# A change to a kernel

A Trainium2 kernel in raw Bass. Each change is traced through the code before it is run; then its result is given, and at the end why.

## The inputs

From the reference program:

~~~python
D_MODEL = 1024
BATCH = 1
SEQ = 256
DEPTH = 2
HEAD_DIM = 64
N_Q_HEADS = 8
N_KV_HEADS = 2
GQA_GROUP = N_Q_HEADS // N_KV_HEADS
ATTN_WIDTH = N_Q_HEADS * HEAD_DIM
KV_WIDTH = N_KV_HEADS * HEAD_DIM
N_CONV_GROUPS = 8
CONV_WIDTH = N_CONV_GROUPS * HEAD_DIM
MIX_WIDTH = ATTN_WIDTH + CONV_WIDTH
CONV_K = 3
WINDOW = 128
BLOCK = 128
D_FF = 2816
NORM_EPS = 1e-6
Q_END = ATTN_WIDTH
K_END = Q_END + KV_WIDTH
V_END = K_END + KV_WIDTH
CB_END = V_END + CONV_WIDTH
CC_END = CB_END + CONV_WIDTH
CH_END = CC_END + CONV_WIDTH
IN_WIDTH = CH_END
DEPTH_2 = 1
N_META = 16
GRID_W = 64
EPS = 1e-6
MLA_HEADS = 8
MLA_NOPE = 128
MLA_ROPE = 64
MLA_V = 128
MLA_Q_RANK = 256
MLA_KV_RANK = 256
MLA_WIDTH = MLA_HEADS * MLA_V
ROPE_BASE = 10000.0
Q_BLOCK = 128
NA_HEADS = 16
NA_HEAD_DIM = 64
NA_WIDTH = NA_HEADS * NA_HEAD_DIM
NA_WIN_R = 8
NA_WIN_C = 16
D_INNER = MLA_WIDTH + NA_WIDTH
IN_SIZES = (MLA_Q_RANK, MLA_KV_RANK, MLA_ROPE, MLA_WIDTH, NA_WIDTH, NA_WIDTH, NA_WIDTH, NA_WIDTH)
def setup_inputs(seed=0):
    out = dict(first_inputs(seed))
    for name, value in second_inputs(seed + 1).items():
        if name != "x":
            out[name + "_2"] = value
    return out
def setup_inputs(seed=0):
    import zlib
    import numpy as np
    out = dict(_drawn_inputs(seed))
    spreads = {}
    factors = {'attn_sink': 4.513,
     'norm_w_2': 6.012,
     'q_lat_norm_w_2': 8.0,
     'kv_lat_norm_w_2': 8.0,
     'mla_qn_w_2': 8.0,
     'mla_qpe_w_2': 8.0,
     'mla_kn_w_2': 8.0,
     'mla_kpe_w_2': 8.0,
     'na_q_norm_w_2': 8.0,
     'na_k_norm_w_2': 8.0,
     'na_meta_bias_2': 3.65}
    for name, (base, spread) in spreads.items():
        noise = np.random.default_rng([zlib.crc32(name.encode()), seed]).standard_normal(out[name].shape)
        drawn = base * np.exp(spread * noise) if base else spread * noise
        out[name] = jnp.asarray(drawn.astype(out[name].dtype))
    for name, factor in factors.items():
        out[name] = (out[name] * factor).astype(out[name].dtype)
    return out
~~~

## The kernel

This version passes the check below. Parts that the changes do not touch are left out, as marked.

~~~python
from contextlib import ExitStack
import numpy as np
import concourse.bass as bass
from concourse import mybir
F32 = mybir.dt.float32
F32R = mybir.dt.float32r
ACT = mybir.ActivationFunctionType
ALU = mybir.AluOpType
AX_X = mybir.AxisListType.X
P = 128
D = 1024
KT = D // P
T = 256
META = 16
TM = T + META
LAYERS = 2
FF = 2816
FT = FF // P
EPS = 1e-6
MASKED = -1e30
HEADS, HD, BLK = 8, 64, 128
QT = HEADS * HD // P
CT = 4
MH, MN, MR = 8, 128, 64
NH = 16
GW, WR, WC = 64, 4, 16
RELR, RELC = 15, 31
SLOTS = 4
PRIME = 1
LEAD = SLOTS - 1
# ... lines 31 to 39 left out
        self.pieces, self.start, self.before, self.w8, self.cols = pieces, start, before, w8, cols
# ... lines 41 to 45 left out
    phases, before, w8 = {}, [0] * SLOTS, 0
# ... lines 47 to 51 left out
        before = [b + u for b, u in zip(before, slot_uses(pieces, start))]
# ... lines 53 to 56 left out
MLA_PIECES = 2 + 1 + 2 + 2 + 2 + 2 + 1 + 8
NA_PIECES = 24
FILL = 8 + 8
FILL0 = MLA_PIECES + NA_PIECES
SECOND = FILL0 + FILL + 8
def mla_outputs():
    outs, piece = [], 0
# ... lines 64 to 73 left out
    outs = [("naq", j, base + j) for j in range(8)]
# ... lines 75 to 78 left out
LAG = 1
NORM_WIDTH = {"kv": 256, "kpe": 64, "ql": 256, "kn": 128, "qn": 128, "qpe": 64, "naq": 64, "nak": 64}
TOKENS = {"kv": TM, "kpe": TM, "ql": T, "kn": TM, "qn": T, "qpe": T, "naq": T, "nak": TM, "gate": T}
G_NORM = 0
G_CONV = G_NORM + 8 * KT
G_SINK = G_CONV + LAYERS * CT * 3
G_HEAD = G_SINK + LAYERS * HEADS
HEAD_GAIN = {"kv": 0, "ql": 2, "kn": 4, "qn": 5, "kpe": 6, "qpe": 7, "naq": 8, "nak": 9}
SMALL = G_HEAD + 10
def build(nc, xT, metaT, w8, wd, small, mats, btab, rope, colmask, metabias, relbias, out):
    with ExitStack() as ctx:
        def sem(name):
            return ctx.enter_context(nc.semaphore(name))
        def sb(name, shape, dt=F32, stack=ctx):
            return stack.enter_context(nc.sbuf_tensor(name, shape, dt))
        x = sb("x_res", [P, KT, TM])
# ... lines 95 to 102 stand in the diff
        g32 = sb("gated_32", [P, 2, T])
# ... lines 104 to 113 stand in the diff
        rop = sb("rope_sb", [P, 2, TM])
        cmask = sb("colmask_sb", [P, GW])
        metab = sb("metabias_sb", [P, NH, META])
        mx = sb("row_max", [P, 2 * NH])
        nm = sb("neg_max", [P, 2 * NH])
        sums = sb("row_sums", [P, 2 * NH])
# ... lines 120 to 125 stand in the diff
            glo = sb("g_lo", [P, FT, T], F32R, first)
            bt = sb("btab_sb", [P, HEADS, 3 * BLK], F32, first)
            q32 = sb("q_32", [P, QT, T], F32, first)
            k32 = sb("k_32", [P, T], F32, first)
            v32 = sb("v_32", [P, 2, P], F32, first)
            cc32 = sb("conv_c", [P, T], F32, first)
            u = sb("conv_u", [P, T + 2], F32, first)
            ya = sb("conv_ya", [P, T], F32, first)
# ... lines 134 to 139 stand in the diff
            kn = sb("k_heads", [P, 8, TM], F32, second)
            qn = sb("q_heads", [P, 8, T], F32, second)
            qp = sb("q_rope", [P, MH // 2, T], F32, second)
# ... lines 143 to 150 stand in the diff
        raw_full = [sem(f"raw_full{s}") for s in range(SLOTS)]
        hi_ready = [sem(f"hi_ready{s}") for s in range(SLOTS)]
        lo_ready = [sem(f"lo_ready{s}") for s in range(SLOTS)]
        w_used = [sem(f"w_used{s}") for s in range(SLOTS)]
# ... lines 155 to 161 stand in the diff
        ln_done, rstd_done = sem("ln_done"), sem("rstd_done")
        h32_done, h_hi, h_lo = sem("h32_done"), sem("h_hi_done"), sem("h_lo_done")
        x_ready = [sem(f"x_ready{p}") for p in range(2)]
        gate_scaled = [sem(f"gate_scaled{p}") for p in range(2)]
        up_scaled = [sem(f"up_scaled{p}") for p in range(2)]
        silu_done = [sem(f"silu_done{p}") for p in range(2)]
        g_mul = [sem(f"g_mul{p}") for p in range(2)]
        g_hi = [sem(f"g_hi_done{p}") for p in range(2)]
        g_lo = [sem(f"g_lo_done{p}") for p in range(2)]
        qkv_done = sem("qkv_done")
        rs2_done = sem("rs2_done")
        vt_done, v_done = sem("vt_done"), sem("v_done")
        cc_done, u_done, y_step = sem("cc_done"), sem("u_done"), sem("y_step")
        m_done, mix_hi, mix_lo = sem("m_done"), sem("mix_hi"), sem("mix_lo")
        sc_done, s_add, mx_done, nm_done = sem("sc_done"), sem("s_add"), sem("mx_done"), sem("nm_done")
# ... lines 177 to 186 stand in the diff
        fill_taken = sem("fill_taken")
        y_done, y_hi, y_lo = sem("y_done"), sem("y_hi_done"), sem("y_lo_done")
        res_done, stored = sem("res_done"), sem("stored")
# ... lines 190 to 192 left out
            return layer * LAYER_USES[ph.slot(i)] + lap + (ph.uses(i) + PRIME)
        def uses0(n):
# ... lines 195 to 208 stand in the diff
            for s in raw_full:
                sp.sem_inc(s, 16 * PRIME)
            for p in range(2):
                half = slice(p * KT // 2, (p + 1) * KT // 2)
                sp.dma_start(x[:, half, 0:T], xT[:, half]).then_inc(x_loaded[p], 16)
            def load(src, cols, slot, count):
                sp.wait_ge(lo_ready[slot], count - 1)
                sp.dma_start(raw[:, slot, 0:cols], src).then_inc(raw_full[slot], 16)
# ... lines 217 to 242 left out
        @block.gpsimd
        def _(pool):
# ... lines 245 to 252 stand in the diff
                    if k == 0:
                        pool.tensor_copy(acc[:, 0:n], sq[:, 0, 0:n]).then_inc(acc_step, 1)
# ... lines 255 to 267 left out
            for l in range(LAYERS):
                add_squares(3 * l + 1)
                for jj in range(CT):
# ... lines 271 to 275 left out
                    for n, at in enumerate((ya, yb, yc)):
                        pool.tensor_scalar(at[:], u[:, 2 - n:T + 2 - n], tap[2 - n], None, ALU.mult).then_inc(y_step, 1)
                    pool.wait_ge(y_step, c * 6 + (3 + PRIME))
                    pool.tensor_tensor(yb[:], yb[:], yc[:], ALU.add).then_inc(y_step, 1)
                    pool.wait_ge(y_step, c * 6 + (4 + PRIME))
                    pool.tensor_tensor(ya[:], ya[:], yb[:], ALU.add).then_inc(y_step, 1)
                    pool.wait_ge(y_step, c * 6 + (5 + PRIME))
                    pool.tensor_tensor(ya[:], ya[:], rs[:, 0, 0:T], ALU.mult).then_inc(y_step, 1)
                add_squares(3 * l + 2)
# ... lines 285 to 301 stand in the diff
                act.sem_inc(s, PRIME)
            act.dma_start(sml[:], small).then_inc(g_loaded, 16)
            def split(slot, cols, count):
                act.wait_ge(raw_full[slot], count * 16)
                act.wait_ge(w_used[slot], count - 1)
                act.activation(whi[:, slot, 0:cols], raw[:, slot, 0:cols], ACT.Copy).then_inc(hi_ready[slot], 1)
# ... lines 308 to 449 left out
            def split2(piece):
                if piece < SECOND:
                    split(piece % SLOTS, PT8, uses2(piece))
            def gate_tanh(j, b):
                if 2 <= j < 8:
                    act.wait_ge(silu_all, j - 1)
                elif j >= 10:
                    act.wait_ge(fill_taken, j - 9)
# ... lines 458 to 464 stand in the diff
                    for piece in pieces[0:1]:
                        split2(piece + LEAD)
# ... lines 467 to 473 left out
                    if g is not None and outs[st["groups"][g][0]][0] in latw:
                        for i in st["groups"][g]:
# ... lines 476 to 479 left out
                            act.activation(yhi[:, off + k * wid:off + (k + 1) * wid], h32[:, c, 0:wid],
                                           ACT.Copy).then_inc(h_hi, 1)
                    i = n - LAG
                    g = st["done_at"].get(i)
                    if g is not None:
                        members = st["groups"][g]
                        kind = outs[members[0]][0]
                        m = st["normed"][members[-1]]
                        act.wait_ge(sq_used[m % 2], 3 * (m % 2) + m // 2 + 1)
# ... lines 489 to 531 stand in the diff
        def _(dve):
            for s in (*lo_ready, *gate_scaled, *up_scaled, *g_mul, *x_ready, s_add, o_done, cc_done, u_done, m_done):
# ... lines 534 to 637 left out
            def denominators(n, a, b, add_sink):
                dve.wait_ge(exp_done, n + 1)
                src = sums
                if add_sink:
                    dve.tensor_tensor(den[:, a:b], sums[:, a:b], es[:, a:b], ALU.add).then_inc(den_done, 1)
                    dve.wait_ge(den_done, n + 1)
                    src = den
                dve.reciprocal(rec[:, a:b], src[:, a:b]).then_inc(rec_done, 1)
# ... lines 646 to 726 left out
            for k in range(KT):
                dve.scalar_tensor_tensor(out=x[:, k, 0:T], in0=x[:, k, 0:T], scalar=sml[:, 6 * KT + k:6 * KT + k + 1],
# ... lines 729 to 735 stand in the diff
            def normed_dst(kind, k, c):
                if kind in latw:
                    return h32[:, c, 0:TOKENS[kind]]
                if kind in ("kpe", "qpe"):
                    return S[:, c % 2, 0:TOKENS[kind]]
                return {"kn": kn, "nak": kn, "qn": qn, "naq": qn}[kind][:, k, :]
            def silu(count, j, gate, taken):
# ... lines 743 to 759 stand in the diff
                    pieces = st["pieces"].get(n, [])
                    for piece in pieces[0:1]:
                        split2(piece + LEAD)
                    i = n - LAG - 2
                    if i in st["ropes"]:
                        c, nt = st["ropes"][i], TOKENS[outs[i][0]]
                        dst = kp[:] if outs[i][0] == "kpe" else qp[:, outs[i][1], :]
# ... lines 767 to 785 left out
                    if g is not None:
                        dve.wait_ge(rstd_done, 8 + g + 1)
                        for i in st["groups"][g]:
# ... lines 789 to 792 left out
                            gain = G_HEAD + HEAD_GAIN[kind] + (k if kind in latw else 0)
# ... lines 794 to 797 left out
                            ins.then_inc(pj_taken, 1)
                    i = n - LAG
                    if 0 <= i < len(outs):
# ... lines 801 to 885 stand in the diff
            for s in w_used:
                pe.sem_inc(s, PRIME)
            def product(o, slot, t, xh, xl, first, last, n=P):
                h, lo = whi[:, slot, t * P:(t + 1) * P], wlo[:, slot, t * P:(t + 1) * P]
                pe.matmul(o, h, xh, start=first, stop=False)
                pe.matmul(o, h, xl, start=False, stop=False)
                return pe.matmul(o, lo, xh, start=False, stop=last)
# ... lines 893 to 1012 left out
            def wout(l, q):
# ... lines 1014 to 1022 left out
                a.then_inc(w_used[s0], 1)
                b.then_inc(w_used[s1], 1)
                for o in range(2, KT):
                    slot = PHASES["wout"].slot(o)
                    pe.wait_ge(lo_ready[slot], uses("wout", o, l))
                    pe.wait_ge(x_ready[o % 2], q * 4 + (o // 2 + PRIME - 4))
                    for k in range(KT):
# ... lines 1030 to 1036 stand in the diff
                qkv(l, l * 3 + 1)
                conv(l)
# ... lines 1039 to 1046 left out
            def begin(piece):
                pe.wait_ge(lo_ready[piece % SLOTS], uses2(piece))
            def run(outs, n):
# ... lines 1050 to 1067 left out
                elif kind in ("kn", "qn", "qpe"):
# ... lines 1069 to 1073 left out
                    for i in range(2):
                        c = src + i * wid
                        mm = product(o[:, 0:TOKENS[kind]], slot, 2 * (k % 4) + i, yhi[:, c:c + wid],
                                     ylo[:, c:c + wid], i == 0, i == 1)
                elif kind == "uv":
                    tt = k % 3
                    if tt == 0:
# ... lines 1081 to 1089 stand in the diff
                        mm = pe.matmul(o[:], yhi[:, c:c + P], wl, start=False, stop=i == 1)
                else:
                    tt = k % 3
# ... lines 1093 to 1099 stand in the diff
                            pe.matmul(b[:], hlo[:, c:c + P], wh, start=False, stop=False)
                            mm = pe.matmul(b[:], hhi[:, c:c + P], wl, start=False, stop=kp_ == 3 and i == 1)
                        return mm
                    if tt == 0:
                        for kp_ in range(3):
                            begin(piece - 3 + kp_)
                            for tile in range(3):
                                mm = values(kp_, tile)
# ... lines 1108 to 1111 left out
            def sums_of(outs, st, n):
                g = st["done_at"].get(n)
                if g is not None:
# ... lines 1115 to 1118 left out
                    for a, i in enumerate(st["groups"][g]):
                        m = st["normed"][i]
                        sum_squares(m % 2, 32 + m // 2 + 1, a == 0, i == st["groups"][g][-1], TOKENS[kind],
# ... lines 1122 to 1134 stand in the diff
                        c, nt = st["ropes"][i], TOKENS[outs[i][0]]
                        pe.wait_ge(pj_taken, st["n0"] + i + 1)
                        if c >= 1:
# ... lines 1138 to 1207 stand in the diff
                    mm = product(o, slot, k, yhi[:, y], ylo[:, y], k == 0, k == KT - 1)
                mm.then_inc(w_used[slot], 1)
# ... lines 1210 to 1230 stand in the diff
                    mm = product(bank[o][:, 0:T], slot, k, yhi[:, y], ylo[:, y], k == 0, k == KT - 1)
                    if k == KT - 1:
                        mm.then_inc(w_used[slot], 1)
            for o in range(2, 8):
                piece = FILL0 + FILL + o
# ... lines 1236 to 1242 stand in the diff
    return n + 1 == len(outs) or outs[n + 1][2] != outs[n][2]
def mid_outputs(outs, n):
    before = 0 if outs is MLA else sum(not ends_piece(MLA, i) for i in range(len(MLA)))
# ... lines 1246 to 1249 left out
    for n, (kind, k, piece) in enumerate(outs):
        st["pieces"][n] = list(range(seen, piece + 1))
        seen = piece + 1
        if kind in NORM_WIDTH:
# ... lines 1254 to 1263 left out
MLA, NA = mla_outputs(), na_outputs()
ST_MLA = structure(MLA, 0, 0, 0, 0)
ST_NA = structure(NA, len(MLA), len(ST_MLA["groups"]), len(ST_MLA["normed"]), MLA_PIECES)
MLA_SCALE = float(np.float32((MN + MR) ** -0.5))
# ... lines 1268 to 1307 left out
    qlat, kvlat, kpe, gmla, naq, nak, nav, gna = (w[:, cut[i]:cut[i + 1]] for i in range(8))
# ... lines 1309 to 1315 left out
    for n, (kind, _, _) in enumerate(MLA):
# ... lines 1317 to 1351 left out
    bias = a["na_rel_bias_2"][0].reshape(NH, -1)
    at = [((np.arange(6)[None, :, None] + 5 - half) * RELC + WC - 1 + c[None, None, :] - c[:, None, None])
          for half in range(2)]
    rel = bias[:, np.concatenate(at, 0)]
# ... lines 1356 to 1370 left out
~~~

## The check

Each version is built for the chip and then run in the instruction-level simulator with its race detector on. The run must end, and the outputs must be finite and agree with the reference within bounds. A version can fail by a data race, a semaphore race, a deadlock, NaN or inf, wrong values, a read of memory that it has not written, or a refusal by the build. The simulator fills memory that was never written with NaN and refuses most reads of bytes that still belong to an earlier tile. The race detector takes semaphore waits and drains, with what follows from them, as order. Queue order serves between TensorE's matmuls and transposes, except in the row-tile case below; on another engine it does not order a compute instruction's write after an earlier compute instruction's read, whatever the distance. It also counts as data races, when nothing orders them, two engines on one PSUM bank and 32-partition quadrant, reads included; two matmuls from different row tiles of one tiling mode into one bank and quadrant; and two Pool instructions in which different Q7 cores both read or both write the same 16 partitions, the cores being counted from each operand's start partition. A wait on an engine's compute instruction covers its earlier compute instructions. Most reads of SBUF or PSUM bytes last written under another tensor's name are refused, padding included.

## Change 1, to the kernel above

~~~diff
--- before.py
+++ after.py
@@ -95,8 +95,8 @@
         raw = sb("w_raw", [P, SLOTS, PTD])
         whi = sb("w_hi", [P, SLOTS, PTD], F32R)
         wlo = sb("w_lo", [P, SLOTS, PTD], F32R)
-        hhi = sb("h_hi", [P, KT * TM + P - META], F32R)
-        hlo = sb("h_lo", [P, KT * TM + P - META], F32R)
+        hhi = sb("h_hi", [P, KT * TM], F32R)
+        hlo = sb("h_lo", [P, KT * TM], F32R)
         sq = sb("squares", [P, 2, TM])
         h32 = sb("h_32", [P, 4, TM])
         sg = sb("silu_gate", [P, 2, T])
@@ -104,10 +104,11 @@
         lnv = sb("ln_mean", [P, 2, TM])
         acc = lnv[:, 1]
         rs = sb("rstd", [P, 2, TM])
-        S = sb("scores_sb", [P, 2, 3 * BLK])
-        Pr = sb("probs", [P, 2, 3 * BLK])
-        PT = sb("probs_T", [P, 2, 3 * BLK])
-        O32 = sb("attn_out", [P, 2, D])
+        s_all = sb("scores_sb", [P, 4 * TM])
+        pr_all = sb("probs", [P, 4 * TM])
+        PT = sb("probs_T", [P, 4, 3 * BLK])
+        S, Pr = (a[:, 0:6 * BLK].rearrange("p (s c) -> p s c", s=2) for a in (s_all, pr_all))
+        S4, Pr4 = (a[:].rearrange("p (s c) -> p s c", s=4) for a in (s_all, pr_all))
         sml = sb("small_sb", [P, SMALL])
         mat = sb("mats_sb", [P, 3, P])
         ones = sb("ones_sb", [P, P])
@@ -120,6 +121,7 @@
         es = sb("sink_terms", [P, 2 * HEADS])
         den = sb("denominators", [P, 2 * NH])
         rec = sb("reciprocals", [P, 2 * NH])
+        vmask = sb("meta_rows", [P, 1])
         ident, ones64, rot = mat[:, 0, :], mat[:, 1, :], mat[:, 2, :]
         with ExitStack() as first:
             ghi = sb("g_hi", [P, FT, T], F32R, first)
@@ -134,6 +136,7 @@
             yb = sb("conv_yb", [P, T], F32, first)
             yc = sb("conv_yc", [P, T], F32, first)
             m32 = sb("mix_32", [P, 2, T], F32, first)
+            O32 = sb("attn_out", [P, 2, D // 2], F32, first)
         with ExitStack() as second:
             yhi = sb("y_hi", [P, 16 * T], F32R, second)
             ylo = sb("y_lo", [P, 16 * T], F32R, second)
@@ -143,8 +146,9 @@
             V = sb("v_heads", [P, 3, D], F32, second)
             kp = sb("k_rope", [P, TM], F32, second)
             sgate = sb("silu_all", [P, 8, T], F32, second)
-            rel = sb("rel_bias", [P, 2, 6, GW], F32, second)
-        QL0 = 2 * TM + P - META
+            rel = sb("rel_bias", [P, 4, TM], F32, second)
+        QL0 = 2 * TM
+        KEYS = (0, BLK, TM - BLK)
         latw = {"kv": (0, TM), "ql": (QL0, T)}
         bank = [ctx.enter_context(nc.psum_tensor(f"bank{i}", [P, 512], F32)) for i in range(8)]
         SCORE, TRANS, OUT, SUM = 4, (5, 7), (6, 1), 7
@@ -155,7 +159,7 @@
         x_loaded = [sem(f"x_loaded{p}") for p in range(2)]
         g_loaded = sem("g_loaded")
         c_loaded, b_loaded = sem("c_loaded"), sem("b_loaded")
-        const_set, pad_set = sem("const_set"), sem("pad_set")
+        const_set, second_set = sem("const_set"), sem("second_set")
         sq_done = [sem(f"sq_done{p}") for p in range(2)]
         acc_step, sum_done = sem("acc_step"), sem("sum_done")
         sq_used = [sem(f"sq_used{p}") for p in range(2)]
@@ -177,10 +181,11 @@
         exp_done, den_done, rec_done = sem("exp_done"), sem("den_done"), sem("rec_done")
         tr_done, pt_done, pv_done, o_done = sem("tr_done"), sem("pt_done"), sem("pv_done"), sem("o_done")
         ot_done = sem("ot_done")
+        pn_done = sem("pn_done")
         fx_done = sem("fx_done")
         pj_done, pj_taken = sem("pj_done"), sem("pj_taken")
         rot_done, rt_done, rope_done = sem("rot_done"), sem("rt_done"), sem("rope_done")
-        rel_loaded = [sem(f"rel_loaded{p}") for p in range(2)]
+        rel_loaded = [sem(f"rel_loaded{p}") for p in range(4)]
         rel_ready = sem("rel_ready")
         silu_all = sem("silu_all_done")
         th_done = sem("th_done")
@@ -195,14 +200,20 @@
             return n + PRIME
         def uses2(i):
             return LAYERS * LAYER_USES[i % SLOTS] + i // SLOTS + (1 + PRIME)
-        def y32(y):
-            return (sg if y >= 8 and y // 2 % 2 else g32)[:, y % 2]
+        def unit(v0, step, hh):
+            return v0 + 2 * step + hh
+        U0 = LAYERS * HEADS
+        STEPS0 = LAYERS * HEADS
         def wait_output(eng, outs, n):
             piece = outs[n][2]
             if ends_piece(outs, n):
                 eng.wait_ge(w_used[piece % SLOTS], uses2(piece))
             else:
                 eng.wait_ge(pj_done, mid_outputs(outs, n))
+        def fill_out(m):
+            return bank[6 + m % 2][:, 0:T]
+        def score_bank(step, hh, mla):
+            return bank[2 * (step % 2) + hh if mla else hh][:, 0:TM]
         C_LOADS = 16 * 5
         @block.sync
         def _(sp):
@@ -245,8 +256,6 @@
             pool.sem_inc(y_step, PRIME)
             pool.memset(ones[:], 1.0).then_inc(const_set, 1)
             pool.memset(u[:, 0:2], 0.0).then_inc(const_set, 1)
-            pool.memset(hhi[:, KT * TM:].bitcast(F32), 0.0).then_inc(pad_set, 1)
-            pool.memset(hlo[:, KT * TM:].bitcast(F32), 0.0).then_inc(pad_set, 1)
             def add_squares(q, n=T, tiles=range(KT - 1)):
                 for i, k in enumerate(tiles):
                     pool.wait_ge(sq_done[k % 2], q * 4 + k // 2 + 1)
@@ -285,17 +294,17 @@
                 add_squares(3 * l + 3)
             add_squares(7, TM, range(0, KT, 2))
             pool.wait_ge(fx_done, KT)
-            pool.memset(yhi[:, 2 * TM:QL0].bitcast(F32), 0.0).then_inc(pad_set, 1)
-            pool.memset(ylo[:, 2 * TM:QL0].bitcast(F32), 0.0).then_inc(pad_set, 1)
-            for h in range(NH):
-                if h >= 2:
-                    pool.wait_ge(s_add, LAYERS * HEADS + 2 * (2 * (h - 1)) + PRIME)
-                pool.dma_start(rel[:, h % 2], relbias[h]).then_inc(rel_loaded[h % 2], 16)
-                pool.wait_ge(rel_loaded[h % 2], 16 * (h // 2 + 1))
-                if h == 0:
-                    pool.wait_ge(c_loaded, C_LOADS)
-                pool.tensor_tensor(rel[:, h % 2], rel[:, h % 2],
-                                   cmask[:].unsqueeze(1).broadcast_to([P, 6, GW]), ALU.add).then_inc(rel_ready, 1)
+            pool.wait_ge(c_loaded, C_LOADS)
+            for i in range(2 * NH):
+                h, t = 2 * (i // 4) + i % 2, i // 2 % 2
+                if i >= 4:
+                    pool.wait_ge(s_add, U0 + i - 3 + PRIME)
+                pool.dma_start(rel[:, i % 4, 0:T], relbias[h][:, 2 - 2 * t:6 - 2 * t, :].rearrange("p r c -> p (r c)"))\
+                    .then_inc(rel_loaded[i % 4], 16)
+                pool.tensor_copy(rel[:, i % 4, T:TM], metab[:, h, :])
+                pool.wait_ge(rel_loaded[i % 4], 16 * (i // 4 + 1))
+                r4 = rel[:, i % 4, 0:T].rearrange("p (r c) -> p r c", r=4)
+                pool.tensor_tensor(r4, r4, cmask[:].unsqueeze(1).broadcast_to([P, 4, GW]), ALU.add).then_inc(rel_ready, 1)
         @block.scalar
         def _(act):
             for s in (*hi_ready, *silu_done, pt_done):
@@ -458,7 +467,7 @@
                 act.activation(sg[:, j % 2], b, ACT.Tanh, scale=0.5).then_inc(th_done, 1)
             def y_high(y):
                 act.wait_ge(y_done, y + 1)
-                act.activation(yhi[:, y * T:(y + 1) * T], y32(y), ACT.Copy).then_inc(y_hi, 1)
+                act.activation(yhi[:, y * T:(y + 1) * T], g32[:, y % 2], ACT.Copy).then_inc(y_hi, 1)
             def projections(outs, st):
                 for n in range(len(outs) + 4):
                     pieces = st["pieces"].get(n, [])
@@ -489,43 +498,43 @@
                         if g - st["g0"] >= 2:
                             act.wait_ge(pj_taken, st["n0"] + st["groups"][g - 2][-1] + 1)
                         rstd(bank[6 + g % 2][:, 0:TOKENS[kind]], g % 2, NORM_WIDTH[kind], TOKENS[kind], 8 + g + 1)
-                    if outs is NA and 0 <= n - 2 < 8:
-                        y_high(n - 2)
                     for piece in pieces[1:]:
                         split2(piece + LEAD)
-            def probs_T(v):
-                act.wait_ge(tr_done, LAYERS * HEADS + v + 1)
-                b = 2 + v % 2
-                act.activation(PT[:, v % 2, 0:2 * BLK], bank[b][:, 0:2 * BLK], ACT.Copy)
-                act.activation(PT[0:META, v % 2, 2 * BLK:3 * BLK], bank[b][0:META, 2 * BLK:3 * BLK],
-                               ACT.Copy).then_inc(pt_done, 1)
-            def attention(v0, units, scale, from_psum):
-                for i in range(units + 2):
-                    m = i // 2
-                    if i >= 2:
-                        probs_T(v0 + i - 2)
-                    if i < units:
-                        v = v0 + i
-                        act.wait_ge(nm_done, LAYERS * HEADS + v + 1)
-                        src = bank[v % 2][:, 0:TM] if from_psum else S[:, v % 2, 0:TM]
-                        act.activation(Pr[:, v % 2, 0:TM], src, ACT.Exp, bias=nm[:, v % 32:v % 32 + 1], scale=scale,
-                                       accum_out=sums[:, v % 32:v % 32 + 1]).then_inc(exp_done, 1)
-                    if from_psum and i % 2 and m < 8:
-                        gate_tanh(m, sgate[:, m])
-                    if not from_psum and i % 2 == 0 and m < FILL:
-                        split2(FILL0 + m + LEAD)
-                    if not from_psum and i % 2 and m < 8:
-                        act.wait_ge(w_used[(FILL0 + m) % SLOTS], uses2(FILL0 + m))
-                        gate_tanh(8 + m, bank[6 + m % 2][:, 0:T])
+            def probs_T(v0, step):
+                for hh in range(2):
+                    v = unit(v0, step, hh)
+                    act.wait_ge(tr_done, U0 + v + 1)
+                    act.activation(PT[:, v % 4], bank[4 + hh][:, 0:3 * BLK], ACT.Copy).then_inc(pt_done, 1)
+            def attention(v0, steps, mla):
+                for i in range(steps + 3):
+                    if i < steps:
+                        for hh in range(2):
+                            v = unit(v0, i, hh)
+                            act.wait_ge(nm_done, U0 + v + 1)
+                            src = score_bank(i, hh, True) if mla else S4[:, v % 4]
+                            act.activation(Pr4[:, v % 4], src, ACT.Exp, bias=nm[:, v % 32:v % 32 + 1],
+                                           scale=1.0 if mla else -1.0, accum_out=sums[:, v % 32:v % 32 + 1])\
+                               .then_inc(exp_done, 1)
+                    if mla and i < steps:
+                        gate_tanh(i, sgate[:, i])
+                    if 1 <= i <= steps:
+                        probs_T(v0, i - 1)
+                    if not mla and i < FILL:
+                        split2(FILL0 + i + LEAD)
+                    if not mla and i < 8:
+                        act.wait_ge(w_used[(FILL0 + i) % SLOTS], uses2(FILL0 + i))
+                        gate_tanh(8 + i, fill_out(i))
+                    p = (i - 3) // 2
+                    if i >= 3 and i % 2:
+                        for y in (2 * p, 2 * p + 1) if mla else (8 + p,):
+                            y_high(y)
             projections(MLA, ST_MLA)
             act.preload_act_table_set("exp_and_others")
-            attention(0, 2 * MH, MLA_SCALE, True)
+            attention(0, MH, True)
             act.preload_act_table_set("natural_log_exp_and_others")
             projections(NA, ST_NA)
             act.preload_act_table_set("exp_and_others")
-            attention(2 * MH, 2 * NH, 1.0, False)
-            for i in range(8):
-                y_high(8 + i)
+            attention(2 * MH, NH, False)
             for piece in range(FILL0 + FILL, SECOND):
                 split2(piece + LEAD)
         @block.vector
@@ -729,7 +738,12 @@
                                          in1=rs[:, 0, 0:T], op0=ALU.mult, op1=ALU.mult).then_inc(fx_done, 1)
             dve.wait_ge(fx_done, KT)
             dve.wait_ge(c_loaded, C_LOADS)
+            for kind, factor in (("qn", MLA_SCALE), ("qpe", MLA_SCALE), ("naq", HD ** -0.5)):
+                gain = G_HEAD + HEAD_GAIN[kind]
+                dve.tensor_scalar(sml[:, gain:gain + 1], sml[:, gain:gain + 1], factor, None, ALU.mult)
+            dve.reduce_sum(vmask[:], ident[:, P - META:P], AX_X).then_inc(second_set, 1)
             norm(7, TM)
+            dve.wait_ge(second_set, 1)
             def split2(piece):
                 if piece < SECOND:
                     split(piece % SLOTS, PT8, uses2(piece))
@@ -743,17 +757,14 @@
                 dve.wait_ge(th_done, count + 1)
                 dve.scalar_tensor_tensor(out=sgate[:, j], in0=sg[:, count % 2], scalar=1.0, in1=gate,
                                          op0=ALU.add, op1=ALU.mult).then_inc(taken, 1)
-            def y_product(y, b):
-                dve.wait_ge(ot_done, LAYERS * QT + y + 1)
-                if 2 <= y < 10:
-                    dve.wait_ge(y_lo, min(y - 1, 8))
-                elif y >= 10:
-                    dve.wait_ge(y_lo, max(y - 3, 8))
-                dve.scalar_tensor_tensor(out=y32(y), in0=b[:, 0:T], scalar=0.5, in1=sgate[:, y % 8],
+            def y_product(y, o):
+                if y >= 2:
+                    dve.wait_ge(y_lo, y - 1)
+                dve.scalar_tensor_tensor(out=g32[:, y % 2], in0=o, scalar=0.5, in1=sgate[:, y % 8],
                                          op0=ALU.mult, op1=ALU.mult).then_inc(y_done, 1)
             def y_low(y):
                 dve.wait_ge(y_hi, y + 1)
-                dve.tensor_tensor(ylo[:, y * T:(y + 1) * T], y32(y),
+                dve.tensor_tensor(ylo[:, y * T:(y + 1) * T], g32[:, y % 2],
                                   yhi[:, y * T:(y + 1) * T].bitcast(F32), ALU.subtract).then_inc(y_lo, 1)
             def projections(outs, st):
                 for n in range(len(outs) + LAG + 3):
@@ -801,85 +812,78 @@
                         kind, k, _ = outs[i]
                         if kind in ("uv", "nav"):
                             c, tt = divmod(k, 3)
-                            np_ = P if tt < 2 else META
                             wait_output(dve, outs, i)
-                            dve.tensor_copy(V[0:np_, tt, c * 512:(c + 1) * 512], bank[out_bank(outs, i)][0:np_, :])\
-                               .then_inc(pj_taken, 1)
+                            v_out, v_in = V[:, tt, c * 512:(c + 1) * 512], bank[out_bank(outs, i)][:]
+                            if tt < 2:
+                                dve.tensor_copy(v_out, v_in).then_inc(pj_taken, 1)
+                            else:
+                                dve.tensor_scalar(v_out, v_in, vmask[:], None, ALU.mult).then_inc(pj_taken, 1)
                         if kind == "gate":
                             wait_output(dve, outs, i)
                             dve.tensor_copy(sgate[:, k], bank[i % 4][:, 0:T]).then_inc(pj_taken, 1)
-                    if outs is NA and 0 <= n - 3 < 8:
-                        y_low(n - 3)
-                    if outs is NA and 0 <= n - 1 < 8:
-                        y_product(n - 1, bank[4 + (n - 1) % 2])
                     for piece in pieces[1:]:
                         split2(piece + LEAD)
-            def out_second(v, width, dst):
-                dve.wait_ge(pv_done, LAYERS * HEADS + v + 1)
-                dve.wait_ge(rec_done, LAYERS * HEADS + v + 1)
-                dve.tensor_scalar(dst, bank[4 + v % 2][:, 0:width], rec[:, v % 32:v % 32 + 1], None, ALU.mult)\
-                   .then_inc(o_done, 1)
-            def attention(v0, units, width, mla):
-                for i in range(units + 3):
-                    m = i // 2
-                    if i < units:
-                        v = v0 + i
-                        h, t = i // 2, i % 2
-                        c = v % 32
-                        dve.wait_ge(sc_done, LAYERS * HEADS + v + 1)
+            def neg_max(v0, step, mla):
+                for hh in range(2):
+                    v = unit(v0, step, hh)
+                    c, scores = v % 32, score_bank(step, hh, mla)
+                    dve.wait_ge(sc_done, U0 + v + 1)
+                    if mla:
+                        dve.tensor_reduce(nm[:, c:c + 1], scores, AX_X, ALU.max, negate=True).then_inc(nm_done, 1)
+                    else:
+                        i = v - v0
+                        dve.wait_ge(rel_ready, i + 1)
+                        dve.tensor_tensor_reduce(S4[:, v % 4], scores, rel[:, i % 4], -1.0, 3.0e38, ALU.add, ALU.min,
+                                                 nm[:, c:c + 1]).then_inc(s_add, 1)
+            def normalise(v0, step):
+                v = unit(v0, step, 0)
+                c = v % 32
+                dve.wait_ge(exp_done, U0 + v + 2)
+                dve.reciprocal(rec[:, c:c + 2], sums[:, c:c + 2]).then_inc(rec_done, 1)
+                dve.wait_ge(rec_done, STEPS0 + v // 2 + 1)
+                for hh in range(2):
+                    pr = Pr4[:, (v + hh) % 4]
+                    dve.tensor_scalar(pr, pr, rec[:, c + hh:c + hh + 1], None, ALU.mult).then_inc(pn_done, 1)
+            def attention(v0, steps, mla):
+                for i in range(steps + 4):
+                    if 1 <= i <= steps:
+                        normalise(v0, i - 1)
+                    if i < steps:
+                        neg_max(v0, i, mla)
+                    if mla and i < steps:
+                        silu(i, i, sgate[:, i], silu_all)
+                    if not mla and i < FILL:
+                        split2(FILL0 + i + LEAD)
+                    m = i - 1
+                    if not mla and 0 <= m < 8:
+                        silu(8 + m, m, fill_out(m), fill_taken)
+                    elif not mla and 8 <= m < FILL:
+                        piece, o = FILL0 + m, m - 8
+                        dve.wait_ge(w_used[piece % SLOTS], uses2(piece))
+                        dve.tensor_tensor(x[:, o, 0:T], fill_out(m), x[:, o, 0:T], ALU.add).then_inc(fill_taken, 1)
+                    if i >= 4 and i % 2 == 0:
+                        p = (i - 4) // 2
+                        for y in (2 * p, 2 * p + 1) if mla else (8 + p,):
+                            y_low(y)
+                    if i >= 3 and i % 2:
+                        p = (i - 3) // 2
                         if mla:
-                            dve.reduce_max(mx[:, c:c + 1], bank[v % 2][:, 0:TM], AX_X).then_inc(mx_done, 1)
+                            dve.wait_ge(pv_done, U0 + unit(v0, i - 2, 1) + 1)
+                            for hh in range(2):
+                                y_product(2 * p + hh, bank[6 + p % 2][:, hh * T:(hh + 1) * T])
                         else:
-                            if t == 0:
-                                dve.wait_ge(rel_ready, h + 1)
-                            if i >= 2:
-                                dve.wait_ge(exp_done, LAYERS * HEADS + v - 1)
-                            dve.scalar_tensor_tensor(
-                                out=S[:, v % 2, 0:T], in0=bank[v % 2][:, 0:T], scalar=HD ** -0.5,
-                                in1=rel[:, h % 2, 2 - 2 * t:6 - 2 * t, :].rearrange("p r c -> p (r c)"),
-                                op0=ALU.mult, op1=ALU.add).then_inc(s_add, 1)
-                            dve.scalar_tensor_tensor(
-                                out=S[:, v % 2, T:TM], in0=bank[v % 2][:, T:TM], scalar=HD ** -0.5,
-                                in1=metab[:, h, :], op0=ALU.mult, op1=ALU.add).then_inc(s_add, 1)
-                            dve.wait_ge(s_add, LAYERS * HEADS + 2 * (i + 1) + PRIME)
-                            dve.reduce_max(mx[:, c:c + 1], S[:, v % 2, 0:TM], AX_X).then_inc(mx_done, 1)
-                        dve.wait_ge(mx_done, LAYERS * HEADS + v + 1)
-                        dve.tensor_scalar(nm[:, c:c + 1], mx[:, c:c + 1], -(MLA_SCALE if mla else 1.0), None,
-                                          ALU.mult).then_inc(nm_done, 1)
-                    if i >= 1 and i <= units:
-                        v = v0 + i - 1
-                        denominators(LAYERS * HEADS + v, v % 32, v % 32 + 1, False)
-                    if i >= 3:
-                        h, t = (i - 3) // 2, (i - 3) % 2
-                        out_second(v0 + i - 3, width, O32[:, t, h * width:(h + 1) * width])
-                    if mla and i % 2 and m < 8:
-                        silu(m, m, sgate[:, m], silu_all)
-                    if not mla and i % 2 and m < FILL:
-                        split2(FILL0 + m + LEAD)
-                    m = i // 2 - 1
-                    if not mla and i % 2 == 0 and 0 <= m < FILL:
-                        if m < 8:
-                            silu(8 + m, m, bank[6 + m % 2][:, 0:T], fill_taken)
-                        else:
-                            piece, o = FILL0 + m, m - 8
-                            dve.wait_ge(w_used[piece % SLOTS], uses2(piece))
-                            dve.tensor_tensor(x[:, o, 0:T], bank[6 + m % 2][:, 0:T], x[:, o, 0:T], ALU.add)\
-                               .then_inc(fill_taken, 1)
+                            dve.wait_ge(pv_done, U0 + unit(v0, i - 2, 1) + 1)
+                            y_product(8 + p, bank[2 + p % 2][:, 0:T])
             projections(MLA, ST_MLA)
-            attention(0, 2 * MH, P, True)
+            attention(0, MH, True)
             projections(NA, ST_NA)
-            attention(2 * MH, 2 * NH, HD, False)
-            for i in range(10):
-                if i < 8:
-                    y_product(8 + i, bank[2 + i % 4])
-                if i >= 2:
-                    y_low(8 + i - 2)
+            attention(2 * MH, NH, False)
             for o in range(8):
                 piece = FILL0 + FILL + o
                 split2(piece + LEAD)
                 dve.wait_ge(w_used[piece % SLOTS], uses2(piece))
                 dve.wait_ge(fill_taken, FILL)
-                dve.tensor_tensor(x[:, o, 0:T], bank[(0, 1, 6, 7)[o % 4]][:, 0:T], x[:, o, 0:T], ALU.add)\
+                dve.tensor_tensor(x[:, o, 0:T], bank[o % 4][:, 0:T], x[:, o, 0:T], ALU.add)\
                    .then_inc(res_done, 1)
         @block.tensor
         def _(pe):
@@ -1030,7 +1034,6 @@
                         mm = product(bank[2 + o % 2][:, 0:T], slot, k, ghi[:, k, :], glo[:, k, :], k == 0, k == KT - 1)
                     mm.then_inc(w_used[slot], 1)
             pe.wait_ge(const_set, 2)
-            pe.wait_ge(pad_set, 2)
             with pe.Fori(0, LAYERS) as l:
                 gate_up("gu1", l, 0, l * 3)
                 down("dn1", l, 0, l * 3 + 1)
@@ -1081,9 +1084,8 @@
                         begin(piece)
                     if k == 0:
                         pe.wait_ge(h_lo, 8 * KT + 2)
-                        pe.wait_ge(pad_set, 4)
                     for i in range(2):
-                        c = latw["kv"][0] + i * TM + tt * P
+                        c = latw["kv"][0] + i * TM + KEYS[tt]
                         wh, wl = whi[:, slot, i * 512:(i + 1) * 512], wlo[:, slot, i * 512:(i + 1) * 512]
                         pe.matmul(o[:], yhi[:, c:c + P], wh, start=i == 0, stop=False)
                         pe.matmul(o[:], ylo[:, c:c + P], wh, start=False, stop=False)
@@ -1093,7 +1095,7 @@
                     def values(kp_, tile):
                         s = (piece - 3 + kp_) % SLOTS
                         for i in range(2):
-                            c = (2 * kp_ + i) * TM + tile * P
+                            c = (2 * kp_ + i) * TM + KEYS[tile]
                             b = bank[out_bank(outs, n - tt + tile)]
                             wh, wl = whi[:, s, i * 512:(i + 1) * 512], wlo[:, s, i * 512:(i + 1) * 512]
                             pe.matmul(b[:], hhi[:, c:c + P], wh, start=kp_ + i == 0, stop=False)
@@ -1122,13 +1124,12 @@
                                     6 + g % 2, lhs)
             def projections(outs, st):
                 for n in range(len(outs) + LAG + 2):
-                    nav = n < len(outs) and outs[n][0] == "nav"
                     if n < len(outs):
-                        if nav and outs[n][1] == 0:
-                            pe.wait_ge(y_done, 8)
                         if n >= 4:
                             pe.wait_ge(pj_taken, st["n0"] + n - 3)
                         run(outs, n)
+                    if outs is NA and n == LAG:
+                        pe.wait_ge(y_done, 8)
                     sums_of(outs, st, n - LAG)
                     i = n - LAG - 1
                     if i in st["ropes"]:
@@ -1138,70 +1139,76 @@
                             pe.wait_ge(rt_done, c)
                         pe.matmul(bank[SCORE][:, 0:nt], rot, S[:, c % 2, 0:nt], start=True, stop=True)\
                           .then_inc(rot_done, 1)
-                    if outs is NA and n < 8:
-                        if n == 0:
-                            pe.wait_ge(o_done, LAYERS * HEADS + 2 * MH + PRIME)
-                        if n >= 2:
-                            pe.wait_ge(y_done, n - 1)
-                        feature_major(bank[4 + n % 2], n)
-            def feature_major(b, j):
-                for t in range(2):
-                    tr = pe.transpose(b[:, t * P:(t + 1) * P], O32[:, t, j * P:(j + 1) * P], ident)
-                tr.then_inc(ot_done, 1)
-            def transposes(v):
-                pe.wait_ge(exp_done, LAYERS * HEADS + v + 1)
-                pe.wait_ge(pt_done, LAYERS * HEADS + v - 1 + PRIME)
-                o, pr = bank[2 + v % 2], Pr[:, v % 2]
-                pe.transpose(o[:, 0:BLK], pr[:, 0:BLK], ident)
-                pe.transpose(o[:, BLK:2 * BLK], pr[:, BLK:2 * BLK], ident)
-                pe.transpose(o[0:META, 2 * BLK:3 * BLK], pr[:, 2 * BLK:TM], ident).then_inc(tr_done, 1)
-            def values_of(v, h, width):
-                pe.wait_ge(pt_done, LAYERS * HEADS + v + (1 + PRIME))
-                pe.wait_ge(o_done, LAYERS * HEADS + v - 1 + PRIME)
-                o, pt = bank[4 + v % 2][:, 0:width], PT[:, v % 2]
-                c = slice(h * width, (h + 1) * width)
-                pe.matmul(o, pt[:, 0:BLK], V[:, 0, c], start=True, stop=False)
-                pe.matmul(o, pt[:, BLK:2 * BLK], V[:, 1, c], start=False, stop=False)
-                pe.matmul(o, pt[0:META, 2 * BLK:3 * BLK], V[0:META, 2, c], start=False, stop=True)\
-                  .then_inc(pv_done, 1)
-            def fill(m, half):
+            def scores(v0, step, mla):
+                p, tok = step // 2, slice(step % 2 * P, (step % 2 + 1) * P)
+                for hh in range(2):
+                    v, o = unit(v0, step, hh), score_bank(step, hh, mla)
+                    if mla:
+                        if step >= 2:
+                            pe.wait_ge(exp_done, U0 + v - 3)
+                        pe.matmul(o, qn[:, 2 * p + hh, tok], kn[:, 2 * p + hh, :], start=True, stop=False)
+                    else:
+                        if step >= 1:
+                            pe.wait_ge(s_add, U0 + v - v0 - 1 + PRIME)
+                        r = slice(hh * HD, (hh + 1) * HD)
+                        pe.matmul(o, qn[r, p, tok], kn[r, p, :], start=True, stop=True).then_inc(sc_done, 1)
+                for hh in range(2) if mla else ():
+                    r, o = slice(hh * MR, (hh + 1) * MR), score_bank(step, hh, True)
+                    pe.matmul(o, qp[r, p, tok], kp[r, :], start=False, stop=True).then_inc(sc_done, 1)
+            def transposes(v0, step):
+                for hh in range(2):
+                    v = unit(v0, step, hh)
+                    pe.wait_ge(pn_done, v + 1)
+                    if step >= 1:
+                        pe.wait_ge(pt_done, U0 + v - 1 + PRIME)
+                    for n, c in enumerate(KEYS):
+                        tr = pe.transpose(bank[4 + hh][:, n * BLK:(n + 1) * BLK], Pr4[:, v % 4, c:c + BLK], ident)
+                    tr.then_inc(tr_done, 1)
+            def values_of(v0, step, mla):
+                p, t = step // 2, step % 2
+                if t == 0 and p >= 2:
+                    pe.wait_ge(y_done, 2 * p - 2 if mla else 8 + p - 1)
+                def value(n, hh):
+                    v, h = unit(v0, step, hh), 2 * p + hh
+                    if mla:
+                        at = hh * T + t * P
+                        o, w = bank[6 + p % 2][:, at:at + P], V[:, n, h * P:(h + 1) * P]
+                    else:
+                        o, w = bank[2 + p % 2][hh * HD:(hh + 1) * HD, t * P:(t + 1) * P], V[:, n, h * HD:(h + 1) * HD]
+                    mm = pe.matmul(o, w, PT[:, v % 4, n * BLK:(n + 1) * BLK], start=n == 0, stop=n == 2)
+                    if n == 2:
+                        mm.then_inc(pv_done, 1)
+                if mla:
+                    for hh in range(2):
+                        pe.wait_ge(pt_done, U0 + unit(v0, step, hh) + (1 + PRIME))
+                        for n in range(3):
+                            value(n, hh)
+                else:
+                    pe.wait_ge(pt_done, U0 + unit(v0, step, 1) + (1 + PRIME))
+                    for n in range(3):
+                        for hh in range(2):
+                            value(n, hh)
+            def fill(m):
                 piece = FILL0 + m
-                if half == 0:
-                    begin(piece)
-                    if m >= 2:
-                        pe.wait_ge(fill_taken, m - 1)
-                    if m == 8:
-                        pe.wait_ge(y_lo, 8)
-                for k in range(4 * half, 4 * half + 4):
+                begin(piece)
+                if m >= 2:
+                    pe.wait_ge(fill_taken, m - 1)
+                if m == 8:
+                    pe.wait_ge(y_lo, 8)
+                for k in range(KT):
                     xh, xl = hcols(k) if m < 8 else (yhi[:, k * T:(k + 1) * T], ylo[:, k * T:(k + 1) * T])
-                    mm = product(bank[6 + m % 2][:, 0:T], piece % SLOTS, k, xh, xl, k == 0, k == KT - 1)
-                if half:
-                    mm.then_inc(w_used[piece % SLOTS], 1)
-            def attention(v0, units, width, mla):
-                for i in range(units + 3):
-                    if i < units:
-                        v, h, t = v0 + i, i // 2, i % 2
-                        if i >= 2:
-                            if mla:
-                                pe.wait_ge(exp_done, LAYERS * HEADS + v - 1)
-                            else:
-                                pe.wait_ge(s_add, LAYERS * HEADS + 2 * (i - 1) + PRIME)
-                        o, tok = bank[v % 2][:, 0:TM], slice(t * P, (t + 1) * P)
-                        if mla:
-                            r = h % 2 * MR
-                            pe.matmul(o, qn[:, h, tok], kn[:, h, :], start=True, stop=False)
-                            pe.matmul(o, qp[r:r + MR, h // 2, tok], kp[r:r + MR, :], start=False, stop=True)\
-                              .then_inc(sc_done, 1)
-                        else:
-                            r = h % 2 * HD
-                            pe.matmul(o, qn[r:r + HD, h // 2, tok], kn[r:r + HD, h // 2, :], start=True, stop=True)\
-                              .then_inc(sc_done, 1)
-                    if not mla and i // 2 < FILL:
-                        fill(i // 2, i % 2)
-                    if 3 <= i:
-                        values_of(v0 + i - 3, (i - 3) // 2, width)
-                    if 1 <= i <= units:
-                        transposes(v0 + i - 1)
+                    mm = product(fill_out(m), piece % SLOTS, k, xh, xl, k == 0, k == KT - 1)
+                mm.then_inc(w_used[piece % SLOTS], 1)
+            def attention(v0, steps, mla):
+                for i in range(steps + 2):
+                    if i < steps:
+                        scores(v0, i, mla)
+                        if not mla:
+                            fill(i)
+                    if i >= 2:
+                        values_of(v0, i - 2, mla)
+                    if 1 <= i <= steps:
+                        transposes(v0, i - 1)
             def y_tiles(o, slot, y0):
                 for k in range(KT):
                     y = slice((y0 + k) * T, (y0 + k + 1) * T)
@@ -1210,21 +1217,14 @@
             projections(MLA, ST_MLA)
             pe.wait_ge(rope_done, 1 + MH // 2)
             pe.wait_ge(pj_taken, len(MLA))
-            attention(0, 2 * MH, P, True)
+            attention(0, MH, True)
             projections(NA, ST_NA)
             pe.wait_ge(pj_taken, len(MLA) + len(NA))
-            pe.wait_ge(y_done, 8)
-            attention(2 * MH, 2 * NH, HD, False)
-            pe.wait_ge(o_done, LAYERS * HEADS + 2 * MH + 2 * NH + PRIME)
-            for j in range(4):
-                feature_major(bank[2 + j], j)
+            attention(2 * MH, NH, False)
             for piece in (FILL0 + FILL, FILL0 + FILL + 1):
                 begin(piece)
             pe.wait_ge(fill_taken, FILL)
             for k in range(KT):
-                if k < 4:
-                    pe.wait_ge(y_done, 8 + k + 1)
-                    feature_major(bank[2 + k], 4 + k)
                 pe.wait_ge(y_lo, 8 + k + 1)
                 for o in range(2):
                     slot, y = (FILL0 + FILL + o) % SLOTS, slice((8 + k) * T, (9 + k) * T)
@@ -1236,7 +1236,7 @@
                 begin(piece)
                 if o >= 4:
                     pe.wait_ge(res_done, o - 3)
-                y_tiles(bank[(0, 1, 6, 7)[o % 4]][:, 0:T], piece % SLOTS, 8)
+                y_tiles(bank[o % 4][:, 0:T], piece % SLOTS, 8)
 def out_bank(outs, n):
     return (4, 5, 0, 1, 2, 3)[outs[n][1]] if outs[n][0] == "nav" else n % 4
 def ends_piece(outs, n):
~~~

### Trace

1. Hunks in order:
- `hhi`/`hlo` lose their pad.
- `s_all`/`pr_all` are `[P, 4*TM]`, viewed as `S`/`Pr` (2 slots) and `S4`/`Pr4` (4 slots). `PT` gets 4 slots.
- `O32` moves to `first`. `vmask` is new. `rel` becomes `[P, 4, TM]`. `KEYS = (0, 128, 144)`.
- Semaphores: `pad_set` goes; `second_set`, `pn_done` and four `rel_loaded` arrive.
- Helpers: `unit`, `U0 = 16`, `STEPS0 = 16`, `fill_out` (banks 6/7), `score_bank`.
- Pool: pads go, and `rel` is loaded per unit.
- ACT: `probs_T` and `attention` run per step of two units.
- DVE: q gains scaled, `vmask` made, values masked, `neg_max`, `normalise`, new `attention` and tail.
- PE: value tiles use `KEYS`; `scores`, `transposes`, `values_of` and `fill` are rewritten; `feature_major` is dropped.

2. Space. Outside the stacks: pads -896 bytes per partition, scores and probs +2560, `PT` +3072, `O32` -8192, `vmask` a few bytes, so about -3450. `first` gains 4096 (net about +640) and `rel` adds 1280 to `second`. Growth is small, and the full total cannot be formed since `PTD` is left out.

3. Third key tile. Does column 144 with 128 columns stay inside 272? 144+128 = 272, so no pad is read. Rows 0..111 repeat tokens 144..255. `vmask` sums `ident[:, 112:128]`, giving 1 on rows 112..127 and 0 elsewhere, and V is multiplied by it. All probabilities are finite, so duplicates contribute 0. `dve.wait_ge(second_set, 1)` precedes the projections and also covers the in-place gain scaling issued before it.

4. Pool `rel`. i = 4p+2t+hh gives h = 2p+hh and that t, matching `unit` order. Reuse at i=4 waits for `s_add` 16+1+1, meaning unit 0 is finished. DMA columns 0:256 and copy columns 256:272 are disjoint. The copy has no increment, but the later `tensor_tensor` increments `rel_ready`, and a wait on it covers the copy.

5. MLA scores. Step 0 uses banks 0/1, step 1 banks 2/3. Step 2, v=4 waits `exp_done` U0+1: unit 0 is out of bank 0. The K=64 row tiles for hh 0 and 1 write different banks. No conflict.

6. Transposes and PT. v=2 waits `pt_done` U0+1+PRIME, so bank 4 has been drained of unit 0. `pn_done` starts at 0 and rises one per unit; v+1 is right. ACT's `exp` for step i reuses `Pr4` slots of step i-2, whose `tr_done` was awaited in `probs_T` at iteration i-1. `PT` slots of step s follow `tr_done` of s, which PE issues after `values_of(s-2)`. Ordered.

7. Values. MLA p=2 waits `y_done` 2, so bank 6 has been read for y 0 and 1. Column groups in a bank run one after another; a `start` clears bits, not data, as the Trainium skill's PSUM page states, so finished groups survive. In NA the hh groups interleave but sit at partitions 0..63 and 64..127, different quadrants, so neither clears the other's bits.

8. Is `sgate` ordered between `silu` and `y_product` on DVE? The last case is y=7 at i=9, with `silu(7)` at i=7. `normalise` at i=8 waits for its own reciprocal on `rec_done`, issued after `silu(7)`; that wait covers it.

9. Loop ends in MLA, steps=8. PE runs i to 9: `values_of` for steps 0..7 gives 16 increments, `pv_done` = U0+16. ACT runs `range(steps + 3)`, i to 10, so its odd iterations 3, 5, 7, 9 give p=0..3. DVE runs `for i in range(steps + 4)`, i = 0..11. Its branch is `if i >= 3 and i % 2:` with no upper bound. Odd trips are 3, 5, 7, 9 and 11. At 9, p=3 and unit(0,7,1)=15 needs U0+16: met. At 11, p=4: `dve.wait_ge(pv_done, U0 + unit(v0, i - 2, 1) + 1)` is unit 19, so U0+20.

10. Can anything else raise `pv_done` to U0+20? Only NA's `values_of`, which is after `projections(NA, ST_NA)` on PE. There, `if n >= 4: pe.wait_ge(pj_taken, st["n0"] + n - 3)` needs `pj_taken` beyond the MLA count. The increments to it come from DVE, in its own `projections(NA, ...)`, behind the blocked wait. PE stops at n=4 and DVE at i=11: a cycle. Is the base U0 sound? The first layers' increments are left out, but the removed `out_second` waited on `LAYERS * HEADS + v + 1` for unit v, so a base of 16 fits the passing code's own counting.

11. The even branch, `if i >= 4 and i % 2 == 0`, gives i = 4, 6, 8, 10, p=0..3: no surplus there.

12. NA `neg_max`. `tensor_tensor_reduce` makes S4 = -(s+rel) and nm as its minimum, and `exp` with scale -1 fits, if the arguments mean scale and seed. Who raises `nm_done`? ACT waits `act.wait_ge(nm_done, U0 + v + 1)` for both kinds. The NA branch ends `.then_inc(s_add, 1)` only; `nm_done` is raised in the MLA branch alone. After MLA it holds U0+16; NA's first unit, v=16, needs U0+17. ACT would never run the first NA `exp`. A second, independent hang.

13. NA `scores` waits. Step 1, unit 2 waits `s_add` U0+1+PRIME: unit 0 read. `fill(m)` waits `fill_taken` m-1 for bank 6/7 reuse. Both close.

14. NA tail. DVE with steps=16 runs i to 19; i=19 gives p=8, y=16, unit(16,17,1) = 51, needing U0+52 against a final U0+48. The surplus trip recurs.

15. Weighing. No race, unwritten read or bad operand shows on printed lines before the end of MLA attention. The surplus DVE trip at i=11 comes on every schedule and blocks PE through `pj_taken`; the missing `nm_done` increment would stop NA anyway. The forecast is a deadlock, with a small chance that an earlier race or a build refusal in unseen rules comes first.

Verdict before the run: it deadlocks (chance of passing: 2 in 100).

### Result

The version deadlocked.

~~~text
DeadlockException: Deadlock detected!
simulate(): machine quiescent with 40 timeline(s) still parked — deadlock:
  core 0 I-2361: parked on SemWait { wait: SyncWait { sync_type: semaphore, id: 115, ant_name: Some("w_used3"), wait_mode: sem_ge_imm, wait_value: Some(79), wait_reg: None }, receive_overhead_ns: 4 }
  core 0 I-4152: parked on SemWait { wait: SyncWait { sync_type: semaphore, id: 167, ant_name: Some("pv_done"), wait_mode: sem_ge_imm, wait_value: Some(36), wait_reg: None }, receive_overhead_ns: 11 }
  core 0 I-7325: parked on SemWait { wait: SyncWait { sync_type: semaphore, id: 111, ant_name: Some("lo_ready3"), wait_mode: sem_ge_imm, wait_value: Some(79), wait_reg: None }, receive_overhead_ns: 29 }
~~~

## Trying a fix

Step 9 found it: `pv_done` 36 is U0+20, the DVE trip i=11. PE's `lo_ready3` and likely ACT's `w_used3`, both 79, follow from unissued splits. Steps 12 and 14 name the rest. A repair must end the loop earlier and give NA's `exp` a raised count.

~~~diff
--- before.py
+++ after.py
@@ -511,5 +511,8 @@
                         for hh in range(2):
                             v = unit(v0, i, hh)
-                            act.wait_ge(nm_done, U0 + v + 1)
+                            if mla:
+                                act.wait_ge(nm_done, U0 + v + 1)
+                            else:
+                                act.wait_ge(s_add, U0 + v - v0 + 1 + PRIME)
                             src = score_bank(i, hh, True) if mla else S4[:, v % 4]
                             act.activation(Pr4[:, v % 4], src, ACT.Exp, bias=nm[:, v % 32:v % 32 + 1],
@@ -846,5 +849,5 @@
                     dve.tensor_scalar(pr, pr, rec[:, c + hh:c + hh + 1], None, ALU.mult).then_inc(pn_done, 1)
             def attention(v0, steps, mla):
-                for i in range(steps + 4):
+                for i in range(steps + 3):
                     if 1 <= i <= steps:
                         normalise(v0, i - 1)
~~~

DVE now ends at i=10 in MLA and i=18 in NA, so the last `y_low` still runs and the surplus odd trip does not. `s_add` rises once per NA unit, with the instruction that writes both S4 and `nm`, so ACT's wait covers both. The risk is a fault in the NA attention, which has not run yet: the argument meaning of `tensor_tensor_reduce`, or a race. The counts traced there close, so a pass is likely. Chance of passing: 82 in 100.

The patched version passed the check.

The run confirms that the shorter DVE loop and ACT's wait on `s_add` together let the program end with correct values; neither hunk was tested alone, and the patched version was not run on a chip. It cures both blocks: the unreachable wait is gone, and `s_add` carries order that ACT's `exp` needs. No overlap or part of the change is given up. The words "must end the loop earlier" above are too strict: an upper bound on the odd branch would remove the surplus wait as well.

## Why change 1 failed

The deciding rule comes from the code: a `wait_ge` passes only if enough increments can come before it. Before the change, `range(units + 3)` with `out_second` on unit i - 3 stopped at the last unit, and both kinds of unit ended in the instruction that raised `nm_done`. A chip would hang as well; the Trainium skill's hang page lists unsatisfiable semaphore waits as a cause.

The trace in hindsight. The forecast was right, and step 9 decided it.

Step 10 is false in "PE stops at n=4 and DVE at i=11". PE parks earlier, on `lo_ready3`, before any n = 4 wait on `pj_taken`. MLA has 20 pieces, and with `LEAD` = 3 DVE had likely split up to piece 22. Piece 23, slot 3, is likely NA output n = 3. Step 15's "blocks PE through `pj_taken`" repeats the error: the block is the missing split.

The result settles step 10's doubt about the U0 base, which rested on left-out lines. Step 12's second fault follows from the printed lines, but no run showed it alone; the patched version has ACT wait on `s_add` in NA, which that branch raises. Step 14's surplus NA trip is gone there too.

To carry over. When a pipelined engine loop is rewritten with new trip counts and parity branches, evaluate each branch at the last trip and compare its wait value with the total increments that can come without that wait passing first. When a reduction is fused into another instruction, check that the semaphore its consumer waits on is still raised.
